# Output-projection weight remainders moved from GpSimd to VectorE, with the hand-over into the first gate unit rescheduled in the trunk

A Trainium2 kernel in raw Bass, reviewed for correctness before it was run.

## The reference

~~~python
import jax, jax.numpy as jnp
from jax import lax
import numpy as np
D_MODEL = 1024
BATCH = 1
SEQ = 512
DEPTH = 2
DEC_BATCH = 8
DEC_SEQ = 8
PAST_LEN = 2048
PAGE_SIZE = 128
N_A_LAYERS = DEPTH // 2
N_B_LAYERS = DEPTH - N_A_LAYERS
A_EXPAND = 128
A_HEADS = D_MODEL // A_EXPAND
A_DK = A_EXPAND
A_DV = D_MODEL // A_HEADS
A_CHUNK = 64
B_HEADS = 16
B_HEAD_DIM = D_MODEL // B_HEADS
Q_BLOCK = 128
D_FF = ((8 * D_MODEL // 3 + 255) // 256) * 256
RMS_EPS = 1e-6
MASK_VALUE = -1e30
MIN_F = 1e-30
kernel_name = 'hgrn2_fox_yoco_step'
F32 = jnp.float32
def rmsnorm(x, g):
    xf = x.astype(F32)
    y = xf * lax.rsqrt(jnp.mean(xf * xf, axis=-1, keepdims=True) + RMS_EPS)
    return (y * g.astype(F32)).astype(x.dtype)
def swiglu_ffn(x, g, w_gu, w_down):
    h = rmsnorm(x, g) @ w_gu
    a, b = jnp.split(h, 2, axis=-1)
    return (jax.nn.silu(a) * b) @ w_down
def gla_chunked(q, k, logf, v, s0):
    B, L, H, DK = q.shape
    DV = v.shape[-1]
    c = min(A_CHUNK, L)
    n = -(-L // c)
    pad = n * c - L
    if pad:
        pw = ((0, 0), (0, pad), (0, 0), (0, 0))
        q, k, logf, v = (jnp.pad(t, pw) for t in (q, k, logf, v))
    def chunks(t):
        return t.reshape(B, n, c, H, t.shape[-1]).transpose(1, 0, 3, 2, 4)
    causal = jnp.tril(jnp.ones((c, c), dtype=bool))[None, None, :, :, None]
    def step(S, inp):
        qc, kc, gc, vc = inp
        b = jnp.cumsum(gc, axis=2)
        diff = b[:, :, :, None, :] - b[:, :, None, :, :]
        decay = jnp.where(causal, jnp.exp(jnp.where(causal, diff, 0.0)), 0.0)
        att = jnp.sum(qc[:, :, :, None, :] * kc[:, :, None, :, :] * decay, axis=-1)
        o = jnp.einsum('bhts,bhsv->bhtv', att, vc) + jnp.einsum('bhtd,bhdv->bhtv', qc * jnp.exp(b), S)
        b_last = b[:, :, -1]
        S = jnp.exp(b_last)[..., None] * S + jnp.einsum(
            'bhsd,bhsv->bhdv', kc * jnp.exp(b_last[:, :, None, :] - b), vc)
        return S, o
    s_fin, o = lax.scan(step, s0, (chunks(q), chunks(k), chunks(logf), chunks(v)))
    o = o.transpose(1, 0, 3, 2, 4).reshape(B, n * c, H, DV)[:, :L]
    return o, s_fin
def hgrn2_mixer(x, s0, norm_g, w_in, lb, o_g, w_out):
    B, L, _ = x.shape
    kd = A_HEADS * A_DK
    vd = A_HEADS * A_DV
    h = rmsnorm(x, norm_g) @ w_in
    q, fz, inp, gate = jnp.split(h, [kd, 2 * kd, 2 * kd + vd], axis=-1)
    q = q.reshape(B, L, A_HEADS, A_DK).astype(F32)
    fz = fz.reshape(B, L, A_HEADS, A_DK).astype(F32)
    v = inp.reshape(B, L, A_HEADS, A_DV).astype(F32)
    lb = lb.reshape(A_HEADS, A_DK).astype(F32)
    f = lb + (1.0 - lb) * jax.nn.sigmoid(fz)
    logf = jnp.log(jnp.maximum(f, MIN_F))
    k = (1.0 - lb) * jax.nn.sigmoid(-fz)
    o, s_new = gla_chunked(q, k, logf, v, s0.astype(F32))
    o = rmsnorm(o, o_g).reshape(B, L, vd).astype(x.dtype) * jax.nn.silu(gate)
    return o @ w_out, s_new
def shared_kv(x, kv_g, w_kvf, b_f, k_g):
    B, L, _ = x.shape
    hd = B_HEADS * B_HEAD_DIM
    h = rmsnorm(x, kv_g) @ w_kvf
    k, v, fz = jnp.split(h, [hd, 2 * hd], axis=-1)
    k = rmsnorm(k.reshape(B, L, B_HEADS, B_HEAD_DIM), k_g)
    v = v.reshape(B, L, B_HEADS, B_HEAD_DIM)
    logf = jax.nn.log_sigmoid(fz.astype(F32) + b_f.astype(F32))
    return k, v, logf
def fox_attention(q, k, v, cq, ck, q_pos, k_pos):
    B, Lq, H, Dh = q.shape
    blk = min(Q_BLOCK, Lq)
    nb = -(-Lq // blk)
    pad = nb * blk - Lq
    if pad:
        q = jnp.pad(q, ((0, 0), (0, pad), (0, 0), (0, 0)))
        cq = jnp.pad(cq, ((0, 0), (0, pad), (0, 0)), mode='edge')
        q_pos = jnp.pad(q_pos, (0, pad), mode='edge')
    qb = q.reshape(B, nb, blk, H, Dh).transpose(1, 0, 2, 3, 4)
    cb = cq.reshape(B, nb, blk, H).transpose(1, 0, 3, 2)
    pb = q_pos.reshape(nb, blk)
    ckt = ck.transpose(0, 2, 1)
    scale = Dh ** -0.5
    def block(args):
        qi, ci, pi = args
        s = jnp.einsum('bqhd,bkhd->bhqk', qi, k).astype(F32) * scale
        s = s + ci[..., None] - ckt[:, :, None, :]
        s = jnp.where(k_pos[None, :] <= pi[:, None], s, MASK_VALUE)
        p = jax.nn.softmax(s, axis=-1).astype(v.dtype)
        return jnp.einsum('bhqk,bkhd->bqhd', p, v)
    o = lax.map(block, (qb, cb, pb))
    return o.transpose(1, 0, 2, 3, 4).reshape(B, nb * blk, H, Dh)[:, :Lq]
def run_trunk(x, a_states, past_k, past_v, past_logf,
              a_norm, a_w_in, a_lb_eff, a_onorm, a_w_out,
              kv_norm, w_kvf, b_f, k_norm,
              b_norm, b_wq, q_norm, b_wo,
              ffn_norm, w_gate_up, w_down):
    B, L, _ = x.shape
    past_len = 0 if past_k is None else past_k.shape[1]
    new_a = []
    for layer in range(DEPTH):
        if layer < N_A_LAYERS:
            o, s = hgrn2_mixer(x, a_states[layer], a_norm[layer], a_w_in[layer],
                               a_lb_eff[layer], a_onorm[layer], a_w_out[layer])
            new_a.append(s)
            x = x + o
        else:
            j = layer - N_A_LAYERS
            if j == 0:
                k_new, v_new, logf_new = shared_kv(x, kv_norm, w_kvf, b_f, k_norm)
                if past_k is None:
                    k_all, v_all = k_new, v_new
                    c_all = jnp.cumsum(logf_new, axis=1)
                else:
                    k_all = jnp.concatenate([past_k, k_new.astype(past_k.dtype)], axis=1)
                    v_all = jnp.concatenate([past_v, v_new.astype(past_v.dtype)], axis=1)
                    c_all = jnp.cumsum(jnp.concatenate([past_logf.astype(F32), logf_new], axis=1), axis=1)
                cq = c_all[:, past_len:]
                q_pos = past_len + jnp.arange(L, dtype=jnp.int32)
                k_pos = jnp.arange(past_len + L, dtype=jnp.int32)
            h = rmsnorm(x, b_norm[j])
            q = rmsnorm((h @ b_wq[j]).reshape(B, L, B_HEADS, B_HEAD_DIM), q_norm[j])
            o = fox_attention(q, k_all.astype(q.dtype), v_all.astype(q.dtype), cq, c_all, q_pos, k_pos)
            x = x + o.reshape(B, L, B_HEADS * B_HEAD_DIM) @ b_wo[j]
        x = x + swiglu_ffn(x, ffn_norm[layer], w_gate_up[layer], w_down[layer])
    return x, jnp.stack(new_a), k_new, v_new, logf_new
def setup_inputs(seed: int = 0) -> dict:
    key = jax.random.key(seed)
    ks = jax.random.split(key, 24)
    n_pages = PAST_LEN // PAGE_SIZE
    n_used = DEC_BATCH * n_pages
    n_pool = (5 * n_used + 3) // 4
    res = (2 * DEPTH) ** -0.5
    sd = D_MODEL ** -0.5
    def nrm(k, shape, s):
        return s * jax.random.normal(k, shape, F32)
    def gain(k, shape):
        return 1.0 + 0.05 * jax.random.normal(k, shape, F32)
    page_table = jax.random.permutation(ks[6], n_pool)[:n_used].reshape(DEC_BATCH, n_pages).astype(jnp.int32)
    return {
        'x_prompt': nrm(ks[0], (BATCH, SEQ, D_MODEL), 1.0),
        'x_sample': nrm(ks[1], (DEC_BATCH, DEC_SEQ, D_MODEL), 1.0),
        'state_hgrn': nrm(ks[2], (N_A_LAYERS, DEC_BATCH, A_HEADS, A_DK, A_DV), 0.5),
        'cache_k': nrm(ks[3], (n_pool, PAGE_SIZE, B_HEADS, B_HEAD_DIM), 1.0),
        'cache_v': nrm(ks[4], (n_pool, PAGE_SIZE, B_HEADS, B_HEAD_DIM), 1.0),
        'cache_logf': jax.nn.log_sigmoid(3.0 + jax.random.normal(ks[5], (n_pool, PAGE_SIZE, B_HEADS), F32)),
        'page_table': page_table,
        'a_norm': gain(ks[7], (N_A_LAYERS, D_MODEL)),
        'a_w_in': nrm(ks[8], (N_A_LAYERS, D_MODEL, 2 * A_HEADS * A_DK + 2 * A_HEADS * A_DV), sd),
        'a_lb': nrm(ks[9], (N_A_LAYERS, A_HEADS * A_DK), 0.5),
        'a_onorm': gain(ks[10], (N_A_LAYERS, A_DV)),
        'a_w_out': nrm(ks[11], (N_A_LAYERS, A_HEADS * A_DV, D_MODEL), sd * res),
        'kv_norm': gain(ks[12], (D_MODEL,)),
        'w_kvf': nrm(ks[13], (D_MODEL, 2 * B_HEADS * B_HEAD_DIM + B_HEADS), sd),
        'b_f': 3.0 + nrm(ks[14], (B_HEADS,), 0.1),
        'k_norm': gain(ks[15], (B_HEAD_DIM,)),
        'b_norm': gain(ks[16], (N_B_LAYERS, D_MODEL)),
        'b_wq': nrm(ks[17], (N_B_LAYERS, D_MODEL, B_HEADS * B_HEAD_DIM), sd),
        'q_norm': gain(ks[18], (N_B_LAYERS, B_HEAD_DIM)),
        'b_wo': nrm(ks[19], (N_B_LAYERS, B_HEADS * B_HEAD_DIM, D_MODEL), sd * res),
        'ffn_norm': gain(ks[20], (DEPTH, D_MODEL)),
        'w_gate_up': nrm(ks[21], (DEPTH, D_MODEL, 2 * D_FF), sd),
        'w_down': nrm(ks[22], (DEPTH, D_FF, D_MODEL), (D_FF ** -0.5) * res),
    }
def reference(x_prompt, x_sample, state_hgrn, cache_k, cache_v, cache_logf, page_table,
              a_norm, a_w_in, a_lb, a_onorm, a_w_out,
              kv_norm, w_kvf, b_f, k_norm,
              b_norm, b_wq, q_norm, b_wo,
              ffn_norm, w_gate_up, w_down):
    p = jax.nn.softmax(a_lb.astype(F32), axis=0)
    lb_eff = jnp.cumsum(p, axis=0) - p[:1]
    weights = (a_norm, a_w_in, lb_eff, a_onorm, a_w_out, kv_norm, w_kvf, b_f, k_norm,
               b_norm, b_wq, q_norm, b_wo, ffn_norm, w_gate_up, w_down)
    s0_prompt = jnp.zeros((N_A_LAYERS, x_prompt.shape[0], A_HEADS, A_DK, A_DV), F32)
    y_prompt, hgrn_prompt, k_prompt, v_prompt, logf_prompt = run_trunk(
        x_prompt, s0_prompt, None, None, None, *weights)
    db, n_pages = page_table.shape
    past_len = n_pages * cache_k.shape[1]
    past_k = cache_k[page_table].reshape(db, past_len, B_HEADS, B_HEAD_DIM)
    past_v = cache_v[page_table].reshape(db, past_len, B_HEADS, B_HEAD_DIM)
    past_logf = cache_logf[page_table].reshape(db, past_len, B_HEADS)
    y_sample, hgrn_sample, k_sample, v_sample, logf_sample = run_trunk(
        x_sample, state_hgrn, past_k, past_v, past_logf, *weights)
    return (y_prompt, y_sample, hgrn_prompt, k_prompt, v_prompt, logf_prompt,
            hgrn_sample, k_sample, v_sample, logf_sample)
_drawn_inputs = setup_inputs
def setup_inputs(seed=0):
    import zlib
    import numpy as np
    out = dict(_drawn_inputs(seed))
    spreads = {}
    factors = {'cache_logf': 2.934, 'a_onorm': 3.198, 'b_norm': 8.0, 'q_norm': 8.0}
    for name, (base, spread) in spreads.items():
        noise = np.random.default_rng([zlib.crc32(name.encode()), seed]).standard_normal(out[name].shape)
        drawn = base * np.exp(spread * noise) if base else spread * noise
        out[name] = __import__('jax').numpy.asarray(drawn.astype(out[name].dtype))
    for name, factor in factors.items():
        out[name] = (out[name] * factor).astype(out[name].dtype)
    return out
~~~

## The kernel before

This version passed the check below.

Parts that the change does not touch are left out, as marked.

~~~python
from contextlib import ExitStack
import numpy as np
import concourse.bass as bass
from concourse import mybir
F32 = mybir.dt.float32
F32R = mybir.dt.float32r
I32 = mybir.dt.int32
ACT = mybir.ActivationFunctionType
ALU = mybir.AluOpType
AX = mybir.AxisListType
P = 128
D = 1024
KD = D // P
SEQ = 512
NB, NQ = 8, 8
NS = NB * NQ
T = SEQ + NS
HALF = T // 2
H = 8
BH, DH = 16, 64
FF = 2816
KF = FF // P
PAGES, PAGE = 16, 128
PAST = PAGES * PAGE
EPS = 1e-6
MIN_F = 1e-30
MASK = -1e30
LEVELS = 7
BEGUN = 7
SLEVELS = 3
# ... lines 31 to 35 left out
def shape_constants():
# ... lines 37 to 39 left out
    c = {
# ... lines 41 to 47 left out
        "c_headrow": np.tile(np.arange(BH)[:, None] == row_head[None, :], (2, 1)),
# ... lines 49 to 52 left out
        "c_rowhead": np.tile(np.repeat(i[:, None] // NQ % 2 == np.arange(2)[None, :], DH, axis=1), (1, 2)),
        "c_batch": np.arange(NS)[:, None] // NQ % 4 == np.arange(4)[None, :],
        "c_quarter": hq // 32 == np.arange(4)[None, :],
        "c_pairs": np.tile(split_masks(32, 5).reshape(32, -1), (4, 1)),
        "c_spairs": np.tile(split_masks(32, SLEVELS).reshape(32, -1), (2, 1)),
# ... lines 58 to 62 left out
class Core:
    def __init__(self, nc, stack):
        self.nc, self.stack, self.open = nc, stack, []
    def sb(self, stack, name, shape, dt=F32):
        return stack.enter_context(self.nc.sbuf_tensor(name, shape, dt))
# ... lines 68 to 70 left out
    def weights(self, stack, name):
        nc = self.nc
        tile = lambda n, dt: stack.enter_context(nc.sbuf_tensor(name + n, [P, KF, P], dt, side="right"))
# ... lines 74 to 82 left out
    def sem(self, name):
        self.open.append(self.nc.alloc_semaphore(name=name))
# ... lines 85 to 228 left out
def hgrn_layer(k, gain, next_weights):
# ... lines 230 to 237 left out
    UNITS = 4
    Q, F, V, G = range(UNITS)
    DIAG = 5
    TWO_BANKS = 5
    zbank = lambda n: 2 if n <= TWO_BANKS and n % 2 else 0
    widths = [T if l < SLEVELS else SEQ for l in range(LEVELS)]
    with ExitStack() as st:
# ... lines 245 to 274 left out
        with nc.Block() as block:
# ... lines 276 to 585 left out
            def _(dve):
                STEPS = LEVELS + 1
# ... lines 588 to 721 left out
class PastDecay:
    TURN, SUM, SPILL, FETCH, STORE, NEW, STORE_NEW, SHIFT = 7, 9, 3, 5, 17, 11, 17, 20
    PAGES_AT = 21
# ... lines 725 to 818 left out
    def pool_low(self, pool, g):
        pool.wait_ge(self.high, g + 1)
        pool.tensor_tensor(self.quarter(self.parts[:, 1], g), self.quarter(self.neg, g), self.quarter(self.parts[:, 0], g).bitcast(F32),
                           ALU.subtract).then_inc(self.low, 1)
    def dve_rows(self, dve, g):
        dve.wait_ge(self.turned, g + 1)
        dst, src = self.spread(g)
        dve.tensor_copy(dst, src).then_inc(self.rows, 1)
    def dve_negate(self, dve, g):
# ... lines 828 to 830 left out
        for p in range(4 * g, 4 * g + 4):
            last = p % 4 * P + P - 1
            dve.wait_ge(self.offset, p + 1)
            dve.tensor_tensor(self.off[:, p + 1:p + 2], self.off[:, p:p + 1], self.bank(g)[:, last:last + 1], ALU.subtract).then_inc(self.offset, 1)
        if g % 2 == 0:
            dve.scalar_tensor_tensor(self.quarter(self.neg, g).rearrange("p (a n) -> p a n", a=4),
                                     self.bank(g).rearrange("p (a n) -> p a n", a=4), -1.0,
                                     self.off[:, 4 * g:4 * g + 4].unsqueeze(2).broadcast_to([P, 4, P]), ALU.mult, ALU.add).then_inc(self.negated, 1)
    def act_negate(self, act, g):
        act.wait_ge(self.offset, 4 * g + 5)
# ... lines 841 to 844 left out
    def pool_new(self, pool):
# ... lines 846 to 849 left out
        while step < NQ:
            if n:
                pool.wait_ge(self.new, n)
            pool.tensor_copy(tile[:, 1 - at, 0:step], tile[:, at, 0:step]).then_inc(self.new, 1)
            pool.tensor_tensor(tile[:, 1 - at, step:NQ], tile[:, at, step:NQ], tile[:, at, 0:NQ - step], ALU.add).then_inc(self.new, 1)
            step, n, at = 2 * step, n + 2, 1 - at
        pool.wait_ge(self.new, n)
        pool.wait_ge(self.offset, PAGES + 1)
        pool.tensor_scalar(self.cnew[:, 0, :], tile[:, at], self.off[:, PAGES:PAGES + 1], None, ALU.subtract).then_inc(self.cum, 1)
        pool.wait_ge(self.cum, 2)
        pool.tensor_scalar(self.cnew[:, 1, :], self.cnew[:, 0, :], -1.0, None, ALU.mult).then_inc(self.cum, 1)
# ... lines 861 to 865 left out
class Pages:
    HOMES = 13
    EARLY, IN_STREAM = 7, 4
    LAG = 20
    STEPS = NB * PAGES // 2
# ... lines 871 to 882 left out
    def mixed_at(self, n):
        last, lag = 2 * self.STEPS, self.LAG
        first, pages = (2 * n - lag, 2) if n < self.STEPS else (last - lag + 4 * (n - self.STEPS), 4)
        return [m for m in range(first, first + pages) if 0 <= m < last]
    def add(self, homes):
        self.homes += homes
    def home(self, which, m):
# ... lines 890 to 893 left out
    def load(self, sp, l, number=None):
# ... lines 895 to 897 left out
        sp.dma_start(self.homes[l % self.HOMES], self.caches[which][bass.ds(number, 1)].rearrange("o t n -> t (o n)")
                     ).then_inc(self.loaded[l % self.HOMES], 16)
    def number(self, sp, l):
        _, m = self.order[l]
        return self.k.page(sp, m // PAGES, m % PAGES)
def attention(k, kf, qf, vrows, oT, past, pages, row_stored, room):
    nc, ps = k.nc, k.ps
    e = {n: k.sem("at_" + n) for n in (
        "const", "fixed", "selected", "filled", "scored", "saved", "mx", "max", "exp", "sum", "inv", "queries", "tailed",
        "vnew", "mixed", "om", "newrows", "headed", "cleared")}
    u = {n: k.sem("pa_" + n) for n in (
        "const", "rounded", "ones", "qhigh", "khigh", "qlow", "klow", "rows", "scored", "max", "exp", "inv", "scaled", "mixed", "done")}
    rload = [k.sem(f"at_rload{s}") for s in range(2)]
    copied = {n: k.sem("at_copied_" + n) for n in ("act", "dve")}
    nextw = {n: k.sem("at_next_" + n) for n in ("loaded", "high", "second", "low")}
    G, C, J = 4, 4, KD
    KSTEPS, LAST, SEQ_STEPS = Pages.STEPS, Pages.STEPS + 5, PAGES // 2
    RING, KSLOTS = 3, 4
    SCORE_BANK, MIX_BANK, UNIT_BANKS, OUT_BANK = 0, 5, (1, 6), 7
    TILE, VW = 2 * 2 * NQ, 2 * P
    U = 8
    FIRST_UNIT, PAIR_STEPS, PARTS_AT, OUT_AT, TAIL_AT = 15, 7, 4, 5, 6
    def exp_step(c, half):
        return SEQ_STEPS * (c + 1) + half
# ... lines 922 to 1003 left out
    def query(b, r):
        return qs[DH * r:DH * (r + 1), :, b * NQ:(b + 1) * NQ].rearrange("p (a j) n -> p a j n", a=2)
    def pairs(rows, c):
        return rows.rearrange("p (a c n) -> p c a n", a=2, c=C)[:, c]
    def unit(w):
# ... lines 1009 to 1011 left out
    with nc.Block() as block:
        @block.sync
        def _(sp):
            AHEAD = pages.HOMES // 4 + 2
# ... lines 1016 to 1044 left out
            def next_weights(n):
                if n == 0:
                    sp.wait_ge(e["scored"], KSTEPS)
                sp.dma_start(k.ring[0][:, n * KD:(n + 1) * KD, :], k.w["b_wo"][0].rearrange("(k p) n -> p k n", p=P)[:, :, n * P:(n + 1) * P]
                             ).then_inc(nextw["loaded"], 16)
            row(0)
            for l in range(pages.EARLY, pages.EARLY + 4):
# ... lines 1052 to 1237 left out
        def _(act):
# ... lines 1239 to 1297 left out
            for n in range(LAST + 1):
# ... lines 1299 to 1337 left out
                if i == PARTS_AT and 0 <= j < KD - 1:
                    query_high(j + 1)
                if n == KSTEPS + 4:
                    act.wait_ge(nextw["loaded"], 32)
                    for tile in range(2):
                        at = slice(tile * KD, (tile + 1) * KD)
                        act.activation(k.ring[1][:, at, :], k.ring[0][:, at, :], ACT.Copy).then_inc(nextw["high"], 1)
        @block.gpsimd
        def _(pool):
            raw, high, low = (r[:, 0:KD, :] for r in k.ring)
            pool.memset(room[:, 0:D + P], 0.0).then_inc(e["cleared"], 1)
            pool.wait_ge(e["cleared"], 1)
            pool.wait_ge(row_stored, 128)
            for rows in (qb, kb):
                pool.memset(rows[DH:DH + 4].bitcast(F32), 1.0).then_inc(u["ones"], 1)
            for j in range(KD):
                if j > 0:
                    pool.wait_ge(u["scored"], U * j)
                for a in range(2):
                    own, other = slice(DH * a, DH * (a + 1)), slice(DH * (1 - a), DH * (2 - a))
                    for rows in (own, other):
                        pool.tensor_copy(ka[rows, a, :], kf[own, j * T:j * T + SEQ]).then_inc(u["khigh"], 1)
                for a in range(2):
                    own, other = slice(DH * a, DH * (a + 1)), slice(DH * (1 - a), DH * (2 - a))
                    pool.wait_ge(u["khigh"], 4 * j + 2 * a + 2)
                    pool.tensor_tensor(kb[0:DH, a, :], kf[own, j * T:j * T + SEQ], ka[own, a, :].bitcast(F32), ALU.subtract
                                       ).then_inc(u["klow"], 1)
                    pool.wait_ge(u["qhigh"], 4 * j + 2 * a + 1)
                    pool.tensor_tensor(qa[other, a, :], qf[own, j * T:j * T + SEQ], qa[own, a, :].bitcast(F32), ALU.subtract
                                       ).then_inc(u["qlow"], 1)
            pool.wait_ge(nextw["high"], 1)
            pool.tensor_tensor(low, raw, high.bitcast(F32), ALU.subtract).then_inc(nextw["low"], 1)
        @block.vector
        def _(dve):
            def key(n, f):
                x = ring["key", n, f]
                dve.wait_ge(e["filled"], x + 1)
                if n > 0:
                    dve.wait_ge(e["scored"], n)
                dve.tensor_copy(kt[:, f, :], ring_bank(x)).then_inc(copied["dve"], 1)
            def group_max(group):
# ... lines 1379 to 1387 left out
            def tail(b):
                n = ring["tail", b]
                dve.wait_ge(e["filled"], n + 1)
                if b > 0:
                    dve.wait_ge(e["exp"], 3 * b)
                dve.tensor_scalar(stail[:], ring_bank(n)[:, 0:NQ], past.shift[:, b:b + 1], None, ALU.add).then_inc(e["tailed"], 1)
                dve.wait_ge(e["tailed"], 2 * b + 1)
                dve.tensor_reduce(mx[:, G:G + 1], stail[:], AX.X, ALU.max).then_inc(e["tailed"], 1)
# ... lines 1396 to 1417 left out
            def sums(c):
                dve.wait_ge(e["exp"], 3 * c + 3)
                if c > 0:
                    dve.wait_ge(e["inv"], c)
                dve.tensor_reduce(total[:], tot[:], AX.X, ALU.add).then_inc(e["sum"], 1)
                dve.wait_ge(e["sum"], c + 1)
                dve.reciprocal(inv[:, c % 2:c % 2 + 1], total[:]).then_inc(e["inv"], 1)
# ... lines 1425 to 1488 left out
                if n < KSTEPS and n % SEQ_STEPS == TAIL_AT:
                    tail(n // SEQ_STEPS)
                if t is not None:
                    unit_scale(2 * t)
                    unit_scale(2 * t + 1)
                if n == 0:
                    queries(1)
                if n % SEQ_STEPS == 2 and 2 <= n // SEQ_STEPS + 1 < NB:
                    queries(n // SEQ_STEPS + 1)
            raw, high, low = (r[:, KD:2 * KD, :] for r in k.ring)
            dve.wait_ge(nextw["high"], 2)
            dve.tensor_tensor(low, raw, high.bitcast(F32), ALU.subtract).then_inc(nextw["second"], 1)
class Split:
    def __init__(self, k, oT, high, low):
        self.k, self.o, self.high, self.low = k, oT[:].rearrange("p (k n) -> p k n", n=T), high, low
        self.rounded, self.rest = k.sem("sr_high"), k.sem("sr_low")
    def scalar(self, act):
        for f in range(KD):
            act.activation(self.high[:, f, :], self.o[:, f, :], ACT.Copy).then_inc(self.rounded, 1)
    def vector(self, dve):
        for f in range(KD):
            dve.wait_ge(self.rounded, f + 1)
            dve.tensor_tensor(self.low[:, f, :], self.o[:, f, :], self.high[:, f, :].bitcast(F32), ALU.subtract).then_inc(self.rest, 1)
A22, A11, S1, S3, A12, S2, S4 = range(7)
def fast_products():
    return ((A11, 0, 0), (S1, 1, 2), (S2, 4, 0), (A12, 2, 1), (S3, 5, 0), (S4, 3, 2), (A22, 6, 0))
def trunk(k, name, gains, layer, w_first, split=None, heads=None, ready=0, begun=0, small=None, spilled=False):
# ... lines 1516 to 1524 left out
    C = len(chunks)
    ROWS = KD // 2
    UNITS = [("o", f) for f in range(KD)]
# ... lines 1528 to 1532 left out
    TAIL = len(UNITS)
    if heads:
        UNITS += [("f", 0)] + [(g, j) for g in "qkv" for j in range(KD)]
    N = len(UNITS)
# ... lines 1537 to 1546 left out
    PRODUCTS = fast_products()
    FOLDS = (S1, S2, S3, S4)
    fast = list(range(KD, TAIL))
    F = len(fast)
    BANKS = ((0, 1, 2), (3, 6, 7))
    DOWN_BANKS = ((0, 6), (2, 2))
    SLOTS, AHEAD, LEAD, HRING = 7, 5, 4, 9
# ... lines 1554 to 1567 left out
    STEPS = len(step_at)
# ... lines 1569 to 1613 left out
    with ExitStack() as st:
# ... lines 1615 to 1636 left out
        XQ = KD // 2
# ... lines 1638 to 1640 left out
        slots = [room[part::2] for part in range(2)]
        def blocks_of(part):
            most = flat((k.xh, k.xl)[part][:]).rearrange("p (b q n) -> p b q n", b=4, q=XQ)
            more = flat_l[:, part * 3 * XQ * HALF:(part + 1) * 3 * XQ * HALF].rearrange("p (b q n) -> p b q n", b=3, q=XQ)
            return most, more
        def combination(t, part, b):
            most, more = blocks_of(part)
            return most[:, b, t // 2, :] if b < 4 else more[:, b - 4, t // 2, :]
        def combinations(t, part, group):
            most, more = blocks_of(part)
            return (most[:, 0:2, t // 2, :], more[:, 0:3, t // 2, :], most[:, 2:4, t // 2, :])[group]
        def hidden(i, part):
            return k.fh[:, part * HRING + i % HRING, :]
        def entered(i):
# ... lines 1655 to 1657 left out
        def groups(t):
            return (1, 2) if t % 2 else (0,)
        def part(tile, n):
            first = plain(n) % 2 * KD
            return tile[:, first:first + KD, 0:width(n)]
        def out(n):
            return ps[0:width(n), bank(n):bank(n) + 2, 0:HALF]
        def operand(m, which, count=1):
# ... lines 1666 to 1669 left out
            return ap if count > 1 else ap[:, 0, :].rearrange("p (q n) -> p q n", n=P)
        def slot(s, part):
            return slots[part][s % SLOTS][:, 0:len(pairs_of(KD + step_at[s][0])) * P].rearrange("p (q n) -> p q n", n=P)
        def mean_bank(r):
# ... lines 1674 to 1676 left out
        with nc.Block() as block:
            @block.sync
            def _(sp):
                def load(n):
# ... lines 1681 to 1684 left out
                    if n >= TAIL and plain(n) < KD + 2:
                        wait_low(sp, base[F - 1])
                    elif n >= 2:
                        sp.wait_ge(e["low"], plain(n) - 1)
                    sp.dma_start(part(wraw, n), w.rearrange("(k p) n -> p k n", p=P)[:, :, first + i * P:first + i * P + width(n)]
                                 ).then_inc(loaded[plain(n) % 2], 16)
                def fetch(n):
                    m, pairs = n - KD, pairs_of(n)
# ... lines 1693 to 1696 left out
                    else:
                        wait_low(sp, base[m - 1])
                    w = (k.w["w_gate_up"] if kind(n) == "g" else k.w["w_down"])[layer]
                    cols = [a * FF + UNITS[n][1] * P if kind(n) == "g" else (2 * UNITS[n][2] + a) * P for a in range(2)]
# ... lines 1701 to 1733 left out
            def _(pe):
                def mean(r):
                    pe.wait_ge(e["added"], (KD - 1) * (r + 1))
                    if r > 0:
                        pe.wait_ge(e["product"], KF)
                    for a in range(2):
                        mm = pe.matmul(ps[:, mean_bank(r) + a, 0:HALF], k.mean[:], rstd[:, a * HALF:(a + 1) * HALF], start=True, stop=True)
                    mm.then_inc(e["summed"], 1)
                def unit(n):
# ... lines 1743 to 1749 left out
                    for t in range(begun if n == 0 else 0, KD):
                        if split and n == 0:
                            pe.wait_ge(split.rest, t + 1)
                        if n == TAIL:
                            pe.wait_ge(e["xlow"], t + 1)
# ... lines 1755 to 1760 left out
                    mm.then_inc(e["used"], 1)
                def banks_ready(n, pos):
                    m = n - KD
                    if pos == 0:
# ... lines 1765 to 1780 left out
                    if pos == 6:
                        pe.wait_ge(e["taken"], take[m, 4] + 1)
                def block_ready(n, pos):
                    s = base[n - KD] + pos
                    if kind(n) == "d":
                        pe.wait_ge(e["poollow"], by_pool[s + 1])
                    else:
                        pe.wait_ge(e["partlow"], s + 1 - by_pool[s + 1])
                    return [slots[i][s % SLOTS] for i in range(2)]
                def product(n, pos):
                    m, pairs = n - KD, pairs_of(n)
                    _, b, _ = PRODUCTS[pos]
                    banks_ready(n, pos)
                    high, low = block_ready(n, pos)
                    for t, q in enumerate(pairs):
                        if m == 0:
                            pe.wait_ge(e["comblow"], combined(2 * q) + (1 if b < 2 else 2 if b >= 4 else 3))
                        at = slice(t * P, (t + 1) * P)
                        for i, (wt, part) in enumerate(((high, 0), (high, 1), (low, 0))):
                            mm = pe.matmul(place(m, pos), wt[:, at], combination(2 * q, part, b), start=pos in (0, 1, 3) and t == 0 and i == 0,
                                           stop=t == len(pairs) - 1 and i == 2, skip_group_check=True)
                    mm.then_inc(e["multiplied"], 1)
                def down(n, pos):
                    pairs = pairs_of(n)
                    _, tile, x = downs(n)[pos]
                    opens = pos == min(y for y in range(4) if downs(n)[y][1] == tile)
                    closes = pos == closing(n, tile)
                    banks_ready(n, pos)
                    high, low = block_ready(n, pos)
                    first = out_banks(n, tile)
                    for t, q in enumerate(pairs):
# ... lines 1812 to 1815 left out
                        for y, (wt, part) in enumerate(((high, 0), (high, 1), (low, 0))):
                            for a in range(2):
                                mm = pe.matmul(ps[:, first + a, 0:HALF], wt[:, at], hidden(i, part)[:, a * HALF:(a + 1) * HALF],
                                               start=opens and t == 0 and y == 0, stop=closes and t == len(pairs) - 1 and y == 2, skip_group_check=True)
                    mm.then_inc(e["multiplied"], 1)
                def turn_out(f):
                    first = turned_bank(f)
                    pe.wait_ge(e["taken"], take[F - ROWS + f // 2, closing(N - ROWS + f // 2, f % 2)] + 1)
                    if f == 0:
                        pe.wait_ge(e["product"], KF)
                    elif f < KD - 1:
                        pe.wait_ge(copied, f)
                    for c in range(4):
                        pe.transpose(ps[:, first, c * P:(c + 1) * P], k.xT[:, f, c * P:(c + 1) * P], k.ident[:])
                    pe.transpose(ps[0:NS, first + 1, 0:P], k.xT[:, f, SEQ:T], k.ident[:]).then_inc(turned, 1)
                for n in range(N):
                    if n not in fast:
                        unit(n)
                    else:
                        for pos in range(steps(n)):
                            (product if kind(n) == "g" else down)(n, pos)
                            if n == KD and pos == 3:
                                mean(0)
                            if not heads and n > TAIL - ROWS and pos in (1, 3):
                                turn_out(2 * (UNITS[n][2] - 1) + (1 if pos == 3 else 0))
                    if heads and n >= TAIL:
                        heads.tensor(pe, n - TAIL)
                if heads:
                    for n in range(N, N + 3):
                        heads.tensor(pe, n - TAIL)
# ... lines 1846 to 1849 left out
            def _(act):
                def round_weights(n):
# ... lines 1852 to 1858 left out
                    else:
                        act.wait_ge(loaded[n % 2], (n - ready) // 2 * 16 + 16)
                    if n == TAIL:
                        wait_low(act, STEPS)
                    elif n != TAIL + 1 and n >= 2:
                        act.wait_ge(e["used"], plain(n) - 1)
                    act.activation(part(wh, n), part(wraw, n), ACT.Copy).then_inc(e["high"], 1)
                def round_part(s):
                    if s >= STEPS:
                        return
                    m, pos = step_at[s]
                    which = block_at(KD + m, pos)
                    if s >= SLOTS:
                        act.wait_ge(e["multiplied"], s - SLOTS + 1)
                    if pos == 0:
                        act.wait_ge(fetched[m % 2], fetches(m))
# ... lines 1875 to 1882 left out
                def round_hidden(i):
                    act.wait_ge(e["product"], i + 1)
                    if i >= HRING:
                        act.wait_ge(e["multiplied"], base[unit_at["d", chunk_of[i - HRING], ROWS - 1] - KD + 1])
                    act.activation(halves(hidden(i, 0)), entered(i), ACT.Copy).then_inc(e["hhigh"], 1)
                def stream(f):
                    act.wait_ge(e["streamed"], f + 1)
                    if f % 2 == 0 and f > 0:
                        act.wait_ge(e["comblow"], combined(f))
                    act.activation((odd if f % 2 else even)[:, 0:2, :], halves(k.xT[:, f, :]), ACT.Copy, scale=gain[:, f:f + 1]
                                   ).then_inc(e["gained"], 1)
                    round_combinations(f)
                    square(f)
                def square(f):
                    if f == KD:
                        act.wait_ge(e["scaled"], KF)
                        act.wait_ge(e["product"], KF)
                    if f % KD == 0:
                        act.activation(rstd[:], k.xT[:, 0, :], ACT.Square).then_inc(e["squared"], 1)
                        return
                    if f % KD >= 3 or f > KD:
                        act.wait_ge(e["added"], f // KD * (KD - 1) + max(f % KD - 2, 0))
# ... lines 1905 to 1915 left out
                def snapshot(n, pos):
                    m, i = n - KD, UNITS[n][1]
                    dst = (kept[:, i % 2, 0, :], up[:, i % 2, :], kept[:, i % 2, 1, :])[pos]
                    if i > 1:
                        act.wait_ge(e["product"], i - 1)
                    elif pos == 0:
                        act.wait_ge(e["added"], KD - 1)
                    act.wait_ge(e["multiplied"], base[m] + pos + 1)
                    act.activation(dst, place(m, pos), ACT.Copy).then_inc(e["snapped"], 1)
                def silu(i):
# ... lines 1926 to 1938 left out
                round_weights(0)
                if split:
                    split.scalar(act)
                round_weights(1)
                for n in range(N):
                    if kind(n) == "o":
                        if n + 2 < KD:
                            round_weights(n + 2)
                        if n == KD - 1:
                            for s in range(3):
                                round_part(s)
                        stream(n)
                        if n == KD - 1:
                            for s in range(3, AHEAD):
                                round_part(s)
                    elif n in fast:
                        for pos in range(steps(n)):
                            if kind(n) == "g" and pos < 3:
                                snapshot(n, pos)
                            round_part(base[n - KD] + pos + AHEAD)
                            if pos == 0 and mixed(n) is not None:
                                round_hidden(mixed(n))
                            if n == KD and pos == 4:
                                root(0)
                            if not heads and n > TAIL - ROWS and pos in (2, 3):
                                copy_out(2 * (UNITS[n][2] - 1) + (1 if pos == 3 else 0))
                            if heads and n == TAIL - 1 and pos == 2:
                                round_weights(TAIL)
                            if kind(n) == "g" and pos == 6:
# ... lines 1968 to 1987 left out
            def _(pool):
# ... lines 1989 to 1994 left out
                    heads.gpsimd(pool)
                for n in range(N):
                    if heads:
                        heads.past_gpsimd(pool, n - TAIL)
                    if n in fast:
                        if kind(n) == "d":
                            for pos in range(4):
                                low_block(n, pos)
                        continue
                    pool.wait_ge(e["high"], plain(n) + 1)
                    if n < ready:
                        pool.sem_inc(e["low"], 1)
                        continue
                    pool.tensor_tensor(part(wl, n), part(wraw, n), part(wh, n).bitcast(F32), ALU.subtract).then_inc(e["low"], 1)
            @block.vector
            def _(dve):
                def weigh(n):
                    if not TAIL <= n < N:
                        return
                    rows = gains["b_norm" if kind(n) == "q" else "kv_norm"]
                    dve.wait_ge(loaded[plain(n) % 2], (plain(n) - ready) // 2 * 16 + 16)
                    dve.tensor_tensor(part(wraw, n), part(wraw, n), rows[:].unsqueeze(2).broadcast_to([P, KD, width(n)]), ALU.mult
                                      ).then_inc(e["weighed"], 1)
                def low_part(s):
                    if s >= STEPS or kind(KD + step_at[s][0]) == "d":
                        return
                    m, pos = step_at[s]
                    dve.wait_ge(e["parthigh"], s + 1)
                    dve.tensor_tensor(slot(s, 1), operand(m, PRODUCTS[pos][0]), slot(s, 0).bitcast(F32), ALU.subtract).then_inc(e["partlow"], 1)
                def fold(n, which):
                    if kind(n) != "g":
                        return
                    m = n - KD
                    if which == S1:
                        dve.wait_ge(fetched[m % 2], fetches(m))
                        if m >= 2:
                            wait_low(dve, base[m - 1])
                    if which in (S2, S4):
                        dve.wait_ge(e["folded"], 4 * gates_before(m) - 4 + FOLDS.index(which))
                    if which == S3:
                        dve.wait_ge(e["folded"], 4 * gates_before(m) - 3)
                    x, y = {S1: (S3, A22), S2: (S1, A11), S3: (S3, A11), S4: (A12, S2)}[which]
                    dve.tensor_tensor(operand(m, which), operand(m, x), operand(m, y), ALU.add).then_inc(e["folded"], 1)
                def add(n):
                    x = halves(k.xT[:, n, :])
                    if spilled:
                        dve.wait_ge(restored[n], 16)
                    dve.wait_ge(e["used"], n + 1)
                    dve.tensor_tensor(x, x, out(n), ALU.add).then_inc(e["streamed"], 1)
                    dve.wait_ge(e["streamed"], n + 1)
                    dve.sem_inc(e["freed"], 1)
                def cross(t):
                    dve.wait_ge(e["gained"], t + 1)
                    if t % 2 == 0:
                        dve.tensor_tensor(even[:, 2, :], even[:, 0, :], even[:, 1, :], ALU.subtract).then_inc(e["crossed"], 1)
                        return
                    dve.tensor_tensor(odd[:, 3, :], odd[:, 1, :], even[:, 1, :], ALU.subtract).then_inc(e["crossed"], 1)
                    dve.wait_ge(e["crossed"], crossings(t) + 1)
                    dve.scalar_tensor_tensor(odd[:, 2, :], odd[:, 3, :], -1.0, even[:, 0, :], ALU.mult, ALU.subtract).then_inc(e["crossed"], 1)
                    dve.wait_ge(e["crossed"], crossings(t) + 2)
                    dve.scalar_tensor_tensor(odd[:, 4, :], odd[:, 2, :], -1.0, odd[:, 0, :], ALU.mult, ALU.subtract).then_inc(e["crossed"], 1)
                def low_combinations(t, which):
                    g = groups(t)[which]
# ... lines 2058 to 2060 left out
                def low_hidden(i):
                    dve.wait_ge(e["hhigh"], i + 1)
                    dve.tensor_tensor(halves(hidden(i, 1)), entered(i), halves(hidden(i, 0)).bitcast(F32), ALU.subtract).then_inc(e["hlow"], 1)
                def accumulate(f):
                    dve.wait_ge(e["squared"], f + 1)
                    if f % KD > 1:
                        dve.wait_ge(e["added"], f // KD * (KD - 1) + f % KD - 1)
                    dve.tensor_tensor(rstd[:], rstd[:], sq[:, f % 2, :], ALU.add).then_inc(e["added"], 1)
                def low(f):
                    dve.wait_ge(e["xhigh"], f + 1)
                    dve.tensor_tensor(k.xl[:, f, :], k.xT[:, f, :], k.xh[:, f, :].bitcast(F32), ALU.subtract).then_inc(e["xlow"], 1)
                def residual(n, tile):
                    m, pos = n - KD, closing(n, tile)
                    x = halves(k.xT[:, 2 * UNITS[n][2] + tile, :])
                    first = out_banks(n, tile)
                    if UNITS[n][1] > 0:
                        dve.wait_ge(e["taken"], take[unit_at["d", UNITS[n][1] - 1, UNITS[n][2]] - KD, closing(unit_at["d", UNITS[n][1] - 1, UNITS[n][2]], tile)] + 1)
                    dve.wait_ge(e["multiplied"], base[m] + pos + 1)
                    dve.tensor_tensor(x, x, ps[:, first:first + 2, 0:HALF], ALU.subtract).then_inc(e["taken"], 1)
                def second_up(n):
                    m, i = n - KD, UNITS[n][1]
                    dve.wait_ge(e["snapped"], snap[m, 1] + 1)
                    dve.wait_ge(e["multiplied"], base[m] + 5)
                    dve.tensor_tensor(up[:, i % 2, :], up[:, i % 2, :], place(m, 4), ALU.add).then_inc(e["taken"], 1)
                def gates(n):
                    m, i = n - KD, UNITS[n][1]
                    dve.wait_ge(e["snapped"], snap[m, 2] + 1)
                    dve.wait_ge(e["multiplied"], base[m] + 6)
                    if i > 0:
                        dve.wait_ge(e["scaled"], i)
                    dve.tensor_tensor(gate, kept[:, i % 2], ps[:, BANKS[m % 2][1]:BANKS[m % 2][1] + 2, 0:HALF], ALU.add).then_inc(e["taken"], 1)
                def gated(n):
                    m, i = n - KD, UNITS[n][1]
# ... lines 2094 to 2100 left out
                def multiply(i, m):
                    dst = entered(i)
                    dve.wait_ge(e["scaled"], i + 1)
                    if i < 2:
                        dve.wait_ge(e["comblow"], combined(KD))
                    else:
                        dve.wait_ge(e["hlow"], i - 1)
                    dve.wait_ge(e["multiplied"], base[m + 1])
                    dve.tensor_tensor(dst[:, 0, :], kept[:, i % 2, 0, :], place(m, 6), ALU.mult).then_inc(e["taken"], 1)
                    dve.tensor_tensor(dst[:, 1, :], kept[:, i % 2, 1, :], up[:, i % 2, :], ALU.mult).then_inc(e["product"], 1)
                if split:
                    split.vector(dve)
                for n in range(N):
                    if kind(n) == "o":
                        if n == KD - 1:
                            low_part(0)
                            fold(KD, S1)
                            fold(KD, S2)
                            low_part(1)
                            low_part(2)
                        add(n)
                        cross(n)
                        for g in range(len(groups(n))):
                            low_combinations(n, g)
                        if n > 0:
                            accumulate(n)
                        if n == KD - 1:
                            fold(KD, S3)
                            low_part(3)
                            fold(KD, S4)
                    elif n in fast:
                        last = heads and n > TAIL - ROWS
                        for pos in range(steps(n)):
                            if pos >= steps(n) - 4:
                                fold(n + 1, FOLDS[pos - steps(n) + 4])
                            if pos == 0 and mixed(n) is not None:
                                multiply(mixed(n), n - 1 - KD)
                            if kind(n) == "d":
                                for tile in range(2):
# ... lines 2140 to 2445 left out
OUTS = [("y_prompt", (1, SEQ, D)), ("y_sample", (NB, NQ, D)), ("hgrn_prompt", (1, 1, H, P, P)),
# ... lines 2447 to 2449 left out
def program(nc, a, outs):
    with ExitStack() as stack:
# ... lines 2452 to 2455 left out
        k.ps = stack.enter_context(nc.psum_tensor("ps", [P, 8, 512], F32))
# ... lines 2457 to 2462 left out
        k.cum_prompt = nc.dram_tensor("cum_prompt", [4, BH, SEQ], F32).ap()
        k.neg_decay = nc.dram_tensor("neg_decay", [NB * BH, 2, PAST], F32).ap()
        k.neg_new = nc.dram_tensor("neg_new", [2, NB * BH, NQ], F32).ap()
        k.x_spill = nc.dram_tensor("x_spill", [P, KD * T], F32).ap()
        k.new_decay = nc.dram_tensor("new_decay", [NB, BH * NQ], F32).ap()
# ... lines 2468 to 2484 left out
        with ExitStack() as wide:
            k.fh, k.fh_plain = k.both(wide, "f_h", [P, KF, T])
            with ExitStack() as ring:
                k.weights(ring, "a_")
                k.lb, k.a_lb = (ring.enter_context(nc.sbuf_tensor(n, shape, F32, side="right")) for n, shape in (("lb", [P, KD, 2]), ("a_lbT", [P, KD])))
# ... lines 2490 to 2515 left out
_INS = ["x_prompt", "x_sample", "state_hgrn", "cache_k", "cache_v", "cache_logf", "page_table", "a_norm", "a_w_in", "a_lb",
        "a_onorm", "a_w_out", "kv_norm", "w_kvf", "b_f", "k_norm", "b_norm", "b_wq", "q_norm", "b_wo", "ffn_norm",
        "w_gate_up", "w_down"]
def kernel(**inputs):
# ... lines 2520 to 2525 left out
    aps = {n: nc.dram_tensor("in_" + n, v.shape, mybir.dt.from_np(v.dtype), kind="ExternalInput").ap()
           for n, v in arrays.items()}
    outs = {n: nc.dram_tensor("out_" + n, s, F32, kind="ExternalOutput").ap() for n, s in OUTS}
# ... lines 2529 to 2532 left out
~~~

## The change

Of the eight output-projection weight tiles, the low halves of tiles 2 to 7 are now formed on VectorE, beside the residual adds. GpSimd keeps only the tail units and the down blocks. Attention prepares only the first tile's low half, and the second is formed at the start of the next trunk. Around the last projection tile, squares, roundings, folds and low parts are reordered, and TensorE interleaves products 2 and 3 of the first gate unit so that only the last pair of each has a `comblow` wait for the last combinations.

~~~diff
--- before.py
+++ after.py
@@ -908,9 +908,9 @@
     u = {n: k.sem("pa_" + n) for n in (
         "const", "rounded", "ones", "qhigh", "khigh", "qlow", "klow", "rows", "scored", "max", "exp", "inv", "scaled", "mixed", "done")}
     rload = [k.sem(f"at_rload{s}") for s in range(2)]
     copied = {n: k.sem("at_copied_" + n) for n in ("act", "dve")}
-    nextw = {n: k.sem("at_next_" + n) for n in ("loaded", "high", "second", "low")}
+    nextw = {n: k.sem("at_next_" + n) for n in ("loaded", "high", "low")}
     G, C, J = 4, 4, KD
     KSTEPS, LAST, SEQ_STEPS = Pages.STEPS, Pages.STEPS + 5, PAGES // 2
     RING, KSLOTS = 3, 4
     SCORE_BANK, MIX_BANK, UNIT_BANKS, OUT_BANK = 0, 5, (1, 6), 7
@@ -1343,9 +1343,8 @@
                         at = slice(tile * KD, (tile + 1) * KD)
                         act.activation(k.ring[1][:, at, :], k.ring[0][:, at, :], ACT.Copy).then_inc(nextw["high"], 1)
         @block.gpsimd
         def _(pool):
-            raw, high, low = (r[:, 0:KD, :] for r in k.ring)
             pool.memset(room[:, 0:D + P], 0.0).then_inc(e["cleared"], 1)
             pool.wait_ge(e["cleared"], 1)
             pool.wait_ge(row_stored, 128)
             for rows in (qb, kb):
@@ -1364,10 +1363,8 @@
                                        ).then_inc(u["klow"], 1)
                     pool.wait_ge(u["qhigh"], 4 * j + 2 * a + 1)
                     pool.tensor_tensor(qa[other, a, :], qf[own, j * T:j * T + SEQ], qa[own, a, :].bitcast(F32), ALU.subtract
                                        ).then_inc(u["qlow"], 1)
-            pool.wait_ge(nextw["high"], 1)
-            pool.tensor_tensor(low, raw, high.bitcast(F32), ALU.subtract).then_inc(nextw["low"], 1)
         @block.vector
         def _(dve):
             def key(n, f):
                 x = ring["key", n, f]
@@ -1494,11 +1491,11 @@
                 if n == 0:
                     queries(1)
                 if n % SEQ_STEPS == 2 and 2 <= n // SEQ_STEPS + 1 < NB:
                     queries(n // SEQ_STEPS + 1)
-            raw, high, low = (r[:, KD:2 * KD, :] for r in k.ring)
-            dve.wait_ge(nextw["high"], 2)
-            dve.tensor_tensor(low, raw, high.bitcast(F32), ALU.subtract).then_inc(nextw["second"], 1)
+            raw, high, low = (r[:, 0:KD, :] for r in k.ring)
+            dve.wait_ge(nextw["high"], 1)
+            dve.tensor_tensor(low, raw, high.bitcast(F32), ALU.subtract).then_inc(nextw["low"], 1)
 class Split:
     def __init__(self, k, oT, high, low):
         self.k, self.o, self.high, self.low = k, oT[:].rearrange("p (k n) -> p k n", n=T), high, low
         self.rounded, self.rest = k.sem("sr_high"), k.sem("sr_low")
@@ -1786,21 +1783,24 @@
                         pe.wait_ge(e["poollow"], by_pool[s + 1])
                     else:
                         pe.wait_ge(e["partlow"], s + 1 - by_pool[s + 1])
                     return [slots[i][s % SLOTS] for i in range(2)]
-                def product(n, pos):
+                def product(n, pos, some=slice(0, KD // 2)):
                     m, pairs = n - KD, pairs_of(n)
                     _, b, _ = PRODUCTS[pos]
-                    banks_ready(n, pos)
-                    high, low = block_ready(n, pos)
-                    for t, q in enumerate(pairs):
+                    if some.start == 0:
+                        banks_ready(n, pos)
+                        block_ready(n, pos)
+                    high, low = (slots[i][(base[m] + pos) % SLOTS] for i in range(2))
+                    for t, q in list(enumerate(pairs))[some]:
                         if m == 0:
                             pe.wait_ge(e["comblow"], combined(2 * q) + (1 if b < 2 else 2 if b >= 4 else 3))
                         at = slice(t * P, (t + 1) * P)
                         for i, (wt, part) in enumerate(((high, 0), (high, 1), (low, 0))):
                             mm = pe.matmul(place(m, pos), wt[:, at], combination(2 * q, part, b), start=pos in (0, 1, 3) and t == 0 and i == 0,
                                            stop=t == len(pairs) - 1 and i == 2, skip_group_check=True)
-                    mm.then_inc(e["multiplied"], 1)
+                    if some.stop == KD // 2:
+                        mm.then_inc(e["multiplied"], 1)
                 def down(n, pos):
                     pairs = pairs_of(n)
                     _, tile, x = downs(n)[pos]
                     opens = pos == min(y for y in range(4) if downs(n)[y][1] == tile)
@@ -1832,9 +1832,16 @@
                     if n not in fast:
                         unit(n)
                     else:
                         for pos in range(steps(n)):
-                            (product if kind(n) == "g" else down)(n, pos)
+                            if kind(n) == "d":
+                                down(n, pos)
+                            elif n == KD and pos == 2:
+                                for some in (slice(0, KD // 2 - 1), slice(KD // 2 - 1, KD // 2)):
+                                    product(n, 2, some)
+                                    product(n, 3, some)
+                            elif n > KD or pos != 3:
+                                product(n, pos)
                             if n == KD and pos == 3:
                                 mean(0)
                             if not heads and n > TAIL - ROWS and pos in (1, 3):
                                 turn_out(2 * (UNITS[n][2] - 1) + (1 if pos == 3 else 0))
@@ -1891,9 +1898,10 @@
                         act.wait_ge(e["comblow"], combined(f))
                     act.activation((odd if f % 2 else even)[:, 0:2, :], halves(k.xT[:, f, :]), ACT.Copy, scale=gain[:, f:f + 1]
                                    ).then_inc(e["gained"], 1)
                     round_combinations(f)
-                    square(f)
+                    if f != KD - 2:
+                        square(f)
                 def square(f):
                     if f == KD:
                         act.wait_ge(e["scaled"], KF)
                         act.wait_ge(e["product"], KF)
@@ -1944,18 +1952,20 @@
                     if kind(n) == "o":
                         if n + 2 < KD:
                             round_weights(n + 2)
                         if n == KD - 1:
-                            for s in range(3):
-                                round_part(s)
+                            round_part(0)
+                            round_part(1)
+                            square(KD - 2)
+                            round_part(2)
+                            round_part(3)
                         stream(n)
-                        if n == KD - 1:
-                            for s in range(3, AHEAD):
-                                round_part(s)
                     elif n in fast:
                         for pos in range(steps(n)):
                             if kind(n) == "g" and pos < 3:
                                 snapshot(n, pos)
+                            if n == KD and pos == 0:
+                                round_part(AHEAD - 1)
                             round_part(base[n - KD] + pos + AHEAD)
                             if pos == 0 and mixed(n) is not None:
                                 round_hidden(mixed(n))
                             if n == KD and pos == 4:
@@ -2000,12 +2010,11 @@
                         if kind(n) == "d":
                             for pos in range(4):
                                 low_block(n, pos)
                         continue
+                    if n < KD:
+                        continue
                     pool.wait_ge(e["high"], plain(n) + 1)
-                    if n < ready:
-                        pool.sem_inc(e["low"], 1)
-                        continue
                     pool.tensor_tensor(part(wl, n), part(wraw, n), part(wh, n).bitcast(F32), ALU.subtract).then_inc(e["low"], 1)
             @block.vector
             def _(dve):
                 def weigh(n):
@@ -2034,8 +2043,14 @@
                     if which == S3:
                         dve.wait_ge(e["folded"], 4 * gates_before(m) - 3)
                     x, y = {S1: (S3, A22), S2: (S1, A11), S3: (S3, A11), S4: (A12, S2)}[which]
                     dve.tensor_tensor(operand(m, which), operand(m, x), operand(m, y), ALU.add).then_inc(e["folded"], 1)
+                def low_weights(n):
+                    if n < ready and not (split and n == 1):
+                        dve.sem_inc(e["low"], 1)
+                        return
+                    dve.wait_ge(e["high"], n + 1)
+                    dve.tensor_tensor(part(wl, n), part(wraw, n), part(wh, n).bitcast(F32), ALU.subtract).then_inc(e["low"], 1)
                 def add(n):
                     x = halves(k.xT[:, n, :])
                     if spilled:
                         dve.wait_ge(restored[n], 16)
@@ -2107,28 +2122,34 @@
                         dve.wait_ge(e["hlow"], i - 1)
                     dve.wait_ge(e["multiplied"], base[m + 1])
                     dve.tensor_tensor(dst[:, 0, :], kept[:, i % 2, 0, :], place(m, 6), ALU.mult).then_inc(e["taken"], 1)
                     dve.tensor_tensor(dst[:, 1, :], kept[:, i % 2, 1, :], up[:, i % 2, :], ALU.mult).then_inc(e["product"], 1)
+                low_weights(0)
                 if split:
                     split.vector(dve)
+                low_weights(1)
                 for n in range(N):
                     if kind(n) == "o":
                         if n == KD - 1:
-                            low_part(0)
                             fold(KD, S1)
                             fold(KD, S2)
+                            low_part(0)
                             low_part(1)
+                        add(n)
+                        if n + 2 < KD:
+                            low_weights(n + 2)
+                        cross(n)
+                        if n == KD - 1:
                             low_part(2)
-                        add(n)
-                        cross(n)
+                            accumulate(n - 1)
                         for g in range(len(groups(n))):
                             low_combinations(n, g)
-                        if n > 0:
+                        if n == KD - 1:
+                            low_part(3)
+                            fold(KD, S3)
+                            fold(KD, S4)
+                        if n > 0 and n != KD - 2:
                             accumulate(n)
-                        if n == KD - 1:
-                            fold(KD, S3)
-                            low_part(3)
-                            fold(KD, S4)
                     elif n in fast:
                         last = heads and n > TAIL - ROWS
                         for pos in range(steps(n)):
                             if pos >= steps(n) - 4:
~~~

## The check

The check is the build for the chip, then a run in the instruction-level simulator with its race detector on. The run must end, and the outputs must be finite and agree with the reference within bounds. The ways it can end:

A. it passes
B. a data race: two accesses to the same memory (SBUF, PSUM or DRAM) that nothing orders, a PSUM bank conflict among them
C. a semaphore race: a wait that different increments can meet, or an increment or clear that is not ordered with a wait and can change what the wait sees
D. deadlock or hang: instructions wait on each other for ever, whether the build finds the cycle, the simulator stops, or the run times out
E. NaN or inf turns up in an output or on the way
F. wrong values: finite, but they differ from the reference by more than the check allows
G. a read of memory that was never written or still holds another tile's data, or an access out of bounds
H. the build refuses the kernel: no space, an operand or instruction that the hardware rules do not allow, or a check of the builder such as low-precision accumulation
I. the chip stops the program with an error

## The review, before the run

**`e["low"]` counts.** VectorE calls `low_weights(0)`, `low_weights(1)`, then `low_weights(n + 2)` for n = 0..5, which gives eight increments in program order. GpSimd skips `n < KD`, so its first increment is the ninth. That one waits `e["high"]` ≥ 9. ScalarE reaches that count only after `wait_low(act, STEPS)`, which follows every VectorE low increment. The two incrementing engines are therefore ordered in phases. In the trunk without heads, GpSimd never touches this semaphore.

**Ready tiles.** `dve.sem_inc(e["low"], 1)` no longer waits for `high`. For those tiles both halves were made in the previous block, so there is nothing to wait for. The exception is tile 1 with `split`. It waits `high` ≥ 2 and reads raw rows 8..15, which attention loaded and rounded. The next writer of those rows is `load(3)`, which waits `low` ≥ 2, and that increment comes from this very subtraction. This relies on `wraw` being `k.ring[0]`, which the omitted lines should hold.

**Attention.** ScalarE still rounds both tiles. VectorE waits `nextw["high"]` ≥ 1, the same wait GpSimd used for the same bytes. No visible use of `"second"` is left.

**Weight buffer reuse.** Writing `part(wl, n)` waits `high` ≥ n+1. ScalarE raised that after `used` ≥ n−1, so TensorE has finished unit n−2, the last reader of that half.

**Deadlock in the projection loop.** VectorE `add(n)` and ScalarE `round_weights(n + 2)` both need `used` ≥ n+1. `low_weights(n + 2)` needs that rounding, which ScalarE issues before `stream(n)`. The load behind it needs `low` ≥ n+1, already given. At the start, `split.vector` needs only `split.scalar`, and ScalarE's second `high` follows it. No cycle.

**Iteration 7.** ScalarE runs parts 0, 1, `square(6)`, parts 2, 3, then `stream(7)`.
- Parts 1 and 2 need folds S1 and S2, which VectorE now does first. Part 3 is A12 and needs no fold.
- `square(6)` needs `added` ≥ 4 and `square(7)` needs ≥ 5. VectorE has already done `accumulate` 1..5.
- VectorE then runs `add`, `cross`, `low_part(2)`, `accumulate(6)` (`squared` ≥ 7, already met), the combinations, `low_part(3)`, S3, S4 and `accumulate(7)`. `added` reaches 7, as `snapshot` and `mean(0)` require.
- Parts 4 and 5 come after snapshot 0, which besides `added` ≥ 7 needs only product 0. Product 0 needs `partlow` ≥ 1 and `comblow` ≥ 10, and the tenth combination belongs to tile 6.

**Interleaved products.** Product 2 accumulates in destination 0 and product 3 opens destination 1. These are different banks, so the `start` of product 3 clears no bits of product 2. The PSUM page limits that clear to the output's own 2 KiB bank. `t` comes from `enumerate` before slicing, so `start` and `stop` fall on t = 0 and t = 3. Each product increments `multiplied` once, product 2 first. The loop skips `pos == 3` for `KD`, so nothing runs twice. The early use of destination 1 sits behind `partlow` ≥ 4, which VectorE raises after `add(7)`. Any projection bank read is over by then.

**Numerics.** Each bank sees the same additions in the same order. The subtraction keeps its operands and output dtype, a form VectorE already ran in attention.

**Least trust.** `round_part(3)` now writes `slot(3, 0)` before `stream(7)`, so before `streamed` ≥ 8. Previously only slots 0..2 were written that early. If slot 3 shared memory with something unit 7 still reads, this would be a race. The lines that lay out `room` are not shown. The fetched operands and `wh` seem to share memory, since tail rounding waits on all low parts. That wait would not protect slots still being read by TensorE, so the slots are probably not in the weight ring. Folds S1 and S2 no longer wait for `low_part(0)`, but `fetched[0]` still covers the raw reads.

Chances: A 83, B 7, C 2, D 3, E 0.5, F 2, G 1, H 1, I 0.5.

Forecast: A

## The result

The version passed the check. It also gave the right result on a Trainium2 chip.

## Which parts matter

Each of these was run through the same check:

- the change without its part at lines 912 to 1347 (from `nextw = {n: k.sem("at_next_" + n) for n in ("loaded", "high", "second"`) of the kernel before: passed the check
- the change without its part at lines 2038 to 2130 (from `def add(n):`) of the kernel before: deadlocked ("DeadlockException: Deadlock detected! / simulate(): machine quiescent with 53 timeline(s) still parked — deadlock: /   core 0 I-10682: parked on SemWait { wait: SyncWait { sync_type: semaphore, id: 164, ant_name: Some("t0_loaded0"), wait_mode: sem_ge_imm, wait_value: Some(16), wait_reg: None }, receive_overhead_ns: 4 }")

## Why

**Projection remainders on VectorE.** GpSimd skips the eight output tiles with `if n < KD:` and `continue`, so for these tiles `e["low"]` now rises only from `low_weights`. VectorE calls it for 0, for 1, then for `n + 2` with n = 0..5: eight increments.

The run without the VectorE part shows what those increments carry.
- GpSimd's `continue` stands ahead of its own `then_inc(e["low"], 1)`, and `low_weights` is absent, so no printed line raises `low` for these tiles.
- On the sync engine, `load` runs `sp.wait_ge(e["low"], plain(n) - 1)` before its `dma_start`. The load of tile 2 needs `low` ≥ 1 and is never issued.
- ScalarE's `act.wait_ge(loaded[n % 2], (n - ready) // 2 * 16 + 16)` asks for 16 at n = 2 when `ready` is 2. This fits the parked wait on `t0_loaded0` for 16. The message names no engine, and the value of `ready` in that trunk is not printed.

In the full change the ring closes. At trip n, `low` already stands at n + 2, and the load of tile n + 2 needs n + 1. Its rounding needs `used` ≥ n + 1, which `add(n)` has already waited for. The same `used` count protects `part(wl, n + 2)`, whose last reader was unit n.

**Ready tiles.** `dve.sem_inc(e["low"], 1)` announces halves formed in the block before. With `split`, attention now forms only tile 0. The clause `not (split and n == 1)` makes the trunk form tile 1, after `dve.wait_ge(e["high"], n + 1)`. Without that clause, TensorE would use a low half that this code no longer writes (not run). `load(3)` cannot overwrite the raw rows first, because it needs `low` ≥ 2 and this subtraction gives the second increment.

**Split products.** `list(enumerate(pairs))[some]` numbers the pairs before slicing, so t = 0, 1, 2 run first and t = 3 afterwards. Each product therefore has one `start` at most, one `stop`, and its own weight columns. Slicing first would reset t to 0, reopen product 3 and lose three pairs (not run). `if some.stop == KD // 2:` gives one `multiplied` each, product 2 first. `elif n > KD or pos != 3` prevents a second pass. Destinations 0 and 1 are different banks, so opening one clears nothing in the other.

Product 3's readiness waits now stand ahead of product 2's increment. They must not depend on that increment. Its `partlow` ≥ 4 comes from `low_part(3)`, fed by `round_part(3)`, which ScalarE issues before `stream(7)`. By their printed lines neither needs product 2. Had part 3 been rounded after `snapshot(KD, 2)`, which waits for `multiplied` of product 2, TensorE and ScalarE would wait on each other (not run). Any bank waits of `banks_ready` for product 3 are left out, and the full run vouches for them.

**Last projection trip.** ScalarE runs parts 0 and 1, `square(6)`, parts 2 and 3, then `stream(7)`. `square(6)` needs `added` ≥ 4 and VectorE has given 5. VectorE does both folds before low parts 0 and 1, all before `add(7)`. `accumulate(6)` waits `squared` ≥ 7, and `accumulate(7)` brings `added` to the 7 that `snapshot` and `mean(0)` need.

**What stays open.** Leaving out the part at lines 912 to 1347 passed. That version only keeps an unused semaphore and unused names; attention's moved subtraction was not tested alone. The VectorE part was removed as a whole, so its reordering was not tested apart from the increments. No run shown removes the split products, the moved square or the early rounding of part 3 alone. The layout of `room` is not printed, so that slot 3 may be written before unit 7 ends rests on the clean full run.

## On a chip

The version gave the right result on a Trainium2 chip, so what stays open is timing that this run did not meet. By the Trainium skill, page "PSUM — Partial Sum Buffer", an increment executed by the sequencer alone does not show that earlier engine work has completed. If `dve.sem_inc(e["low"], 1)` is such an instruction, its safety rests on the halves it announces having been finished before the block began; the ordering between blocks is not in the printed code.

## The review in hindsight

The review was right to forecast a pass. The deciding step was the count of `low`: eight VectorE increments, set against the loads that need them and the roundings that feed them. The run without those increments deadlocked, and the parked wait shown is on `t0_loaded0`, a semaphore of the load ring the review traced.

It also read the split products correctly: pair numbers taken before the slice, one `multiplied` each, different banks.

There is one real gap. It placed product 3's early matmuls behind `partlow` ≥ 4 as a bank question only, and did not ask whether waits now standing ahead of product 2's increment could depend on that increment. The printed order closes half of it: `round_part(3)` comes before `stream(7)`, and `low_part(3)` comes inside the last projection trip. The other half is `banks_ready`, most of whose lines are left out.

Its least-trusted place, slot 3 written early, was left open, with a guess about memory layout and B at 7. The clean run settles it for this check; the guess itself was not confirmed.

## What to carry to other kernels

When a producer moves to another engine, list every wait on its semaphore, including load gates that only free a buffer, and recount the increments by the new engine's program order. Here the message printed for the move without the new increments names a DMA semaphore, not the one that had lost its source. When two stages are interleaved, check that the waits of the second, now placed earlier, do not depend on the completion of the first, that accumulations left open at the same time do not clear each other's bits by sharing a PSUM bank, and that each stage's first and last flags and completion count occur as often as before the split.
